# A change to a kernel

A Trainium2 kernel in raw Bass. Each change is traced through the code before it is run; then its result is given, and at the end why.

## The inputs

From the reference program:

~~~python
D_MODEL = 1024
BATCH = 1
SEQ = 256
DEPTH = 2
MEM_LEN = 256
GROUP_WIDTH = D_MODEL // 2
D_MIX = 3 * GROUP_WIDTH
MOBA_HEAD_DIM = 64
MOBA_HEADS = GROUP_WIDTH // MOBA_HEAD_DIM
MOBA_BLOCK = 256
MOBA_TOPK = 3
MOBA_Q_CHUNK = 16
HGRN_HEAD_DIM = 128
HGRN_HEADS = GROUP_WIDTH // HGRN_HEAD_DIM
HGRN_CHUNK = 64
MEM_HEAD_DIM = 128
MEM_HEADS = GROUP_WIDTH // MEM_HEAD_DIM
ROPE_THETA = 500000.0
ROPE_DIM = MOBA_HEAD_DIM // 4
NORM_EPS = 1e-6
IN_COLS = 3 * GROUP_WIDTH + 3 * GROUP_WIDTH + GROUP_WIDTH + D_MIX
CHUNK = 64
RMS_EPS = 1e-6
DN_HEADS = 4
DN_DK = 128
DN_DV = 128
DN_CONV = 4
DN_QKV = 2 * DN_HEADS * DN_DK + DN_HEADS * DN_DV
DN_VAL = DN_HEADS * DN_DV
RET_HEADS = 4
RET_DK = 128
RET_DV = 128
RET_QK = RET_HEADS * RET_DK
RET_VAL = RET_HEADS * RET_DV
ROPE_BASE = 10000.0
GN_EPS = 1e-5
POOL_WINDOWS = (2, 4, 8, 16)
POOL_GROUPS = 4
POOL_GROUP = 128
POOL_WIDTH = POOL_GROUPS * POOL_GROUP
N_BRANCH = 3
D_FF = -(-8 * D_MODEL // (3 * 256)) * 256
def setup_inputs(seed=0):
    out = dict(first_inputs(seed))
    for name, value in second_inputs(seed + 1).items():
        if name != "x":
            out[name + "_2"] = value
    return out
def setup_inputs(seed=0):
    import zlib
    import numpy as np
    out = dict(_drawn_inputs(seed))
    spreads = {}
    factors = {'moba_q_norm': 8.0,
     'moba_k_norm': 8.0,
     'hgrn_o_norm': 3.495,
     'mem_norm_g': 8.0,
     'mem_q_norm': 8.0,
     'mem_k_norm': 8.0,
     'hgrn_lb_logits': 3.122,
     'dn_out_norm_2': 3.759,
     'ret_out_norm_2': 3.28}
    for name, (base, spread) in spreads.items():
        noise = np.random.default_rng([zlib.crc32(name.encode()), seed]).standard_normal(out[name].shape)
        drawn = base * np.exp(spread * noise) if base else spread * noise
        out[name] = __import__('jax').numpy.asarray(drawn.astype(out[name].dtype))
    for name, factor in factors.items():
        out[name] = (out[name] * factor).astype(out[name].dtype)
    return out
~~~

## The kernel

This version passes the check below. Parts that the changes do not touch are left out, as marked.

~~~python
import numpy as np
import concourse.bass as bass
from concourse import mybir
import collections
from contextlib import ExitStack
P = 128
S = 256
TT = S // P
D = 1024
KD = D // P
DEPTH = 2
G = D // 2
MEM = 256
F32_COLS = 512
NH_A, DH_A = 8, 64
NH = 4
# ... lines 17 to 30 left out
CONST_AT = {}
_at = 0
for _n, _w in CONST_WIDTHS:
    CONST_AT[_n] = (_at, _w)
    _at += _w
CONST_COLS = _at
# ... lines 37 to 98 left out
ORDER_1 = [f"xT{i}" for i in range(4)] + ["kmT0", "kmT1"] + ["hg1", "hg2", "ihr"] + [f"hg{n}" for n in range(3, 8)] \
    + ["hg0_0", "hg0_1", "hg8", "qmT0", "qmT1"] + [f"ms{h}" for h in range(4)] + [f"mpt{h}" for h in range(4)] + ["qaT0", "qaT1", "kaT0", "kaT1"] \
# ... lines 101 to 103 left out
ORDER_2 = [f"xT{i}" for i in range(4)] + ["ba", "bat", "cg", "gb0", "gb1"] \
# ... lines 105 to 111 left out
STEP_NO = {s: n for n, s in enumerate(STEPS)}
GROUPS_1 = [("KM", KD), ("VM", KD), ("FH", KD), ("QH", KD), ("IH", KD), ("QM", KD), ("QA", KD), ("KA", KD), ("VA", KD),
            ("Z2", KD), ("Z1", KD), ("Z0", KD), ("O0", 12), ("O1", 12)]
GROUPS_2 = [("RQ", KD), ("RK", KD), ("Q", KD), ("K", KD), ("V", KD), ("RV", KD), ("PU", KD), ("RG", KD), ("DZ", KD)] \
    + [(f"G{j}", KD) for j in (2, 3, 4, 5, 0)] + [(f"BP{j}", NH) for j in range(2)] + [(f"BR{j}", NH) for j in range(2)] \
    + [("G1", KD)] + [(f"BD{j}", NH) for j in range(2)] \
    + [("M0", KD), ("M1", KD)] + [(f"F{j}", KD) for j in range(FF_G)] + [("E0", KF), ("E1", KF)]
GROUPS = [(f"A{l}.{g}", k) for l in range(DEPTH) for g, k in GROUPS_1] + [(f"B{l}.{g}", k) for l in range(DEPTH) for g, k in GROUPS_2]
GROUP_NO = {g: n for n, (g, _) in enumerate(GROUPS)}
BY_COLUMN = {f"A{l}.{g}" for l in range(DEPTH) for g in ("QH", "FH")} \
    | {f"B{l}.{g}" for l in range(DEPTH) for g in ("Q", "K", "V")}
COL_1 = {g: 512 * n for n, g in enumerate(["QA", "KA", "VA", "QH", "FH", "IH", "QM", "Z0", "Z1", "Z2"])}
# ... lines 124 to 126 left out
def weight_units():
    out = []
    for g, (_, k) in enumerate(GROUPS):
# ... lines 130 to 141 left out
SPLIT = SPLIT_A | RING_MIX | {f"B{l}.{g}" for l in range(DEPTH) for g in ["M0", "M1"] + [f"F{j}" for j in range(FF_G)] + ["E0", "E1"]}
STAGED = [f"B{l}.{g}" for l in range(DEPTH) for g in ("RQ", "F0")]
STAGED_UNITS = [u for u, (g, _, _) in enumerate(UNITS) if GROUPS[g][0] in STAGED]
RING_UNITS = [u for u in range(len(UNITS)) if u not in STAGED_UNITS]
RING_AT = {u: n for n, u in enumerate(RING_UNITS)}
MIX_HI = 2
MIX_UNITS = {l: [u for u, (g, _, _) in enumerate(UNITS) if GROUPS[g][0] in RING_MIX and GROUPS[g][0][1] == str(l)] for l in range(DEPTH)}
AHEAD = 2
PART_K = 2
PARTS = [(u, k, min(PART_K, nk - k)) for u, (g, _, nk) in enumerate(UNITS) if GROUPS[g][0] in SPLIT for k in range(0, nk, PART_K)]
# ... lines 152 to 163 left out
def last_unit(group):
    return max(u for u, (g, _, _) in enumerate(UNITS) if g == GROUP_NO[group])
def first_unit(group):
    return min(u for u, (g, _, _) in enumerate(UNITS) if g == GROUP_NO[group])
def mixer_program(nc, w, out):
    F = mybir.dt.float32
    FR = mybir.dt.float32r
# ... lines 171 to 174 left out
    with ctx:
        def sb(name, shape, dt=F):
# ... lines 177 to 187 left out
        const = sb("const", [P, CONST_COLS])
        const_byte = nc.sbuf_base - 4 * CONST_COLS
        assert (const_byte - arena_byte) % (4 * LINE) == 0
# ... lines 191 to 201 left out
        w_ba_parts = sb("w_ba_parts", [P, DEPTH, KD, 16], FR)
        def C(name):
            at, width = CONST_AT[name]
            return const[:, at:at + width]
        ident, upper, ones = C("ident"), C("upper"), C("ones")
# ... lines 207 to 209 left out
        upper_lower = const[:, CONST_AT["upper"][0]:CONST_AT["upper"][0] + 4 * P].rearrange("p (t i) -> p t i", t=2)[:, :, 0:P]
        lower = upper_lower[:, 1]
        assert CONST_AT["causal"][0] == CONST_AT["upper"][0] + 2 * P
        decay_c = C("ret_decay").rearrange("p (b h t) -> p b h t", b=2, h=NH)
        def region(at, *shape):
            n = int(np.prod(shape))
            assert at + n <= ARENA
            v = arena[:, at:at + n]
            if len(shape) == 1:
                return v
            names = "abcd"[:len(shape)]
            return v.rearrange(f"p ({' '.join(names)}) -> p {' '.join(names)}",
                               **{c: s for c, s in zip(names[:-1], shape[:-1])})
        R1 = {g: 1024 * n for n, g in enumerate(["QH", "FH", "IH", "QA", "KA", "VA", "QM", "Z0", "Z1", "Z2", "KM", "VM"])}
# ... lines 224 to 229 left out
        a_qs, a_ks, a_B, a_qm, a_lo, a_km, a_st, a_sto, a_rm = (take(1024), take(1024), take(1024), take(1024), take(1024), take(2048),
                                                                take(1024), take(512), take(1024))
        a_QT, a_KT, a_S, a_PT, a_o, a_hi = take(2048), take(1024), take(3072), take(3072), take(1024), take(2048)
        assert at <= ARENA, at
        mem_hat = region(a_memh, TT, KD, P)
        mem_s = region(a_memT, TT, KD, P)
        dtmp, etmp = region(a_memT, NH, S), region(a_memT + 1024, NH, S)
# ... lines 237 to 243 stand in the diff
        restart = region(a_rm, 1024)
        QT, KT = region(a_QT, NH_A, S), region(a_KT, 4, S)
        sco, prT = region(a_S, NH_A, 384), region(a_PT, NH_A, 384)
        msc, mprT = region(a_S, NH, TT, MEM), region(a_PT, NH, 4, P)
        xs = region(a_S, TT, D)
        sq = region(R1["KA"], 2048)
        o_tmp = region(a_o, TT, G)
# ... lines 251 to 253 left out
        R2 = {g: 1024 * n for n, g in enumerate(names_2)}
# ... lines 255 to 279 left out
        def turn(n):
            v = early_turns[:, (n - 1) * P:n * P] if n < 3 else late_turns[:, (n - 3) * P:(n - 2) * P]
            return v[:, None, :].to_broadcast([P, NH, P])
        xs2 = region(b_e, TT, D)
        sq2 = region(b_e, 2048)
        sg = region(b_tmp, 2, 2, S)
# ... lines 286 to 291 stand in the diff
        mix_hi = [part(f"mix_hi{i}", [b_rst, b_gm][i], UNIT_K, F32_COLS) for i in range(MIX_HI)]
        mix_hT_hi = part("mix_hT_hi", b_tmp, TT, KD, P)
        mix_hT_rest = nc.alloc_sbuf_tensor_at("mix_hT_rest", [P, TT, KD, P], FR, offset=hT_byte)
        first_hi = [part("first_hi0", a_hi, UNIT_K, F32_COLS),
                    nc.alloc_sbuf_tensor_at("first_hi1", [P, UNIT_K, F32_COLS], FR, offset=const_byte + 4 * CONST_AT["cos"][0])]
        assert CONST_AT["ret_decay"][0] - CONST_AT["cos"][0] == UNIT_K * F32_COLS
        out_hi = [part(f"out_hi{i}", at_, UNIT_K, F32_COLS) for i, at_ in enumerate((a_qs, a_km))]
        mem_hi, mem_rest = part("mem_hi", a_PT, TT, KD, P), part("mem_rest", a_memT, TT, KD, P)
# ... lines 300 to 305 stand in the diff
        hid_hi, hid_rest = part("hid_hi", R2["RV"], FF_G, 2, S), part("hid_rest", R2["RV"] + FF_G * 2 * S, FF_G, 2, S)
        assert R2["RV"] + 2 * FF_G * 2 * S <= b_x + 2048 and b_kt + 2048 <= b_qd
        mres = region(R2["Q"], TT, D)
        po_hi, po_rest = part("po_hi", R2["K"], 4, S), part("po_rest", R2["PU"], 4, S)
        ret_hi, ret_rest = part("ret_hi", R2["RV"], TT, 4, P), part("ret_rest", R2["RQ"], TT, 4, P)
        dn_hi, dn_rest = part("dn_hi", R2["RG"], TT, 4, P), part("dn_rest", R2["Q"], TT, 4, P)
        sum_hi = [part(f"sum_hi{j}", R2[f"G{4 + j}"], TT, 4, P) for j in range(2)]
        sum_rest = [part(f"sum_rest{j}", R2[f"G{2 + j}"], TT, 4, P) for j in range(2)]
        staged_at = {"B0.RQ": (a_memh, a_memT), "B1.RQ": (R2["V"], R2["RQ"]), "B0.F0": (R2["RV"], R2["PU"]), "B1.F0": (R2["RV"], R2["PU"])}
        staged_raw = {at_: region(at_, UNIT_K, F32_COLS) for ats in staged_at.values() for at_ in ats}
        staged_rest = {at_: part(f"staged_rest{at_}", at_, UNIT_K, F32_COLS) for at_ in staged_raw}
# ... lines 317 to 326 left out
        gp = ctx.enter_context(nc.psum_tensor("gp", [P, 4, F32_COLS], F))
        mp = ctx.enter_context(nc.psum_tensor("mp", [P, 4, F32_COLS], F))
# ... lines 329 to 342 left out
        def sig(name):
            if name not in named:
                named[name] = sem(name)
            return named[name]
# ... lines 347 to 350 left out
        def bank(step, *dims):
            v = mp[:, STEP_NO[step] % 4]
            if len(dims) == 2:
                n = dims[0] * dims[1]
                return v[:, 0:n].rearrange("p (a b) -> p a b", a=dims[0])
            return v[:, 0:dims[0]] if dims else v
# ... lines 357 to 380 left out
        def rows_of(group, k, t):
# ... lines 382 to 398 left out
            if n[0] == "F":
# ... lines 400 to 422 left out
        def unit_loads(u):
# ... lines 424 to 437 left out
            j = int(n[-1]) if n[0] != "F" else int(n[1:])
# ... lines 439 to 455 left out
        def _(sp):
# ... lines 457 to 462 left out
            for u in range(1, len(UNITS)):
# ... lines 464 to 474 left out
                if u == SLOTS + 1:
# ... lines 476 to 480 left out
                    sp.dma_start(C("inv_freq"), w["shape_constants"][:, CONST_AT["inv_freq"][0]:CONST_COLS]).then_inc(loaded["gain1"], 16)
# ... lines 482 to 486 left out
                if u in STAGED_UNITS:
# ... lines 488 to 491 left out
                    elif l == 0:
                        sp.wait_ge(sig("mem_gained"), 4 + TT)
                        sp.wait_ge(sig("hg_factors"), 9 * DEPTH)
                    else:
                        sp.wait_ge(w_used, halves_until(last_unit(f"B{l - 1}.F{FF_G - 1}")))
# ... lines 497 to 515 left out
        def _(pe):
            state = {"unit": 0, "step": 0}
            def begin(step, *waits):
                n = STEP_NO[step]
                assert n == state["step"], (step, STEPS[state["step"]])
                state["step"] += 1
                if n >= 4:
                    pe.wait_ge(step_read[n % 4], n // 4)
                for wait in waits:
                    pe.wait_ge(*wait)
            def end(ins):
                ins.then_inc(step_done, 1)
            def transposes(step, tiles, *waits):
                begin(step, *waits)
                for j, tile in enumerate(tiles):
                    last = nc.tensor.transpose(bank(step)[:, P * j:P * j + P], tile, ident)
                end(last)
            def split_part(n, t_range, tile_ready=None, terms=(0, 1, 2)):
# ... lines 534 to 542 left out
                if group in BY_COLUMN:
                    h_hi, h_rest = columns_of(group)
                    for k in range(k1, k1 + nk):
                        for c in range(4):
                            o = group_bank(group, c // 2)[:, S * (c % 2):S * (c % 2) + S]
                            for i, (a, b) in enumerate(((hi, h_hi), (hi, h_rest), (rest, h_hi))):
                                last = nc.tensor.matmul(o, a[:, k, P * c:P * c + P], b[:, :, k0 + k, :],
                                                        start=(k0 + k == 0 and c % 2 == 0 and i == 0),
                                                        stop=(k0 + k == KD - 1 and i == 2), skip_group_check=True)
                else:
                    for t in t_range:
                        if tile_ready is not None:
                            pe.wait_ge(*tile_ready(t))
                        for k in range(k1, k1 + nk):
                            kk = k0 + k
                            s_hi, s_rest = rows_of(group, kk, t)
                            for i in terms:
                                a, b = ((s_hi, hi), (s_hi, rest), (s_rest, hi))[i]
                                last = nc.tensor.matmul(group_bank(group, t), a, b[:, k, :],
                                                        start=(kk == k_first and i == 0), stop=(kk == k_last and i == 2))
                return last
# ... lines 564 to 575 left out
            def split_tail(count, between={}, signal=True, banks_of=None, rows=None):
                first = state["unit"]
                state["unit"] += count
                for t in range(TT):
                    for u in range(first, first + count):
# ... lines 581 to 594 left out
                        for n in range(parts_until(u - 1), parts_until(u)):
                            if (t, u - first, "halfway") in between and n > parts_until(u - 1):
                                between[t, u - first, "halfway"]()
                            last = split_part(n, (t,), terms=(2,) if rounded_first else (0, 1, 2))
                            if t == TT - 1:
                                last.then_inc(w_used, 1)
                        if t == 0 and signal and GROUPS[g][0][3:] in ("M0", "O0") and u == last_unit(GROUPS[g][0]):
                            last.then_inc(sig("first_half"), 1)
                    if t == 0 and signal:
                        last.then_inc(sig("first_tile"), 1)
# ... lines 605 to 630 left out
            begin("colM", (loaded["gain0"], 16))
            end(nc.tensor.transpose(bank("colM")[:, 0:16], small[0:16, 0:P], ident[0:16, 0:16]))
# ... lines 633 to 638 left out
            def columns():
                begin("colA", (loaded["rows"], 16 * 5))
                end(nc.tensor.transpose(bank("colA")[:, 0:COL_A_ROWS], small[0:COL_A_ROWS, 0:P], ident[0:COL_A_ROWS, 0:COL_A_ROWS]))
                begin("colB", (loaded["rows_b"], 16 * (1 + len(COL_B))))
                end(nc.tensor.transpose(bank("colB")[:, 0:COL_B_ROWS], small[0:COL_B_ROWS, P:2 * P], ident[0:COL_B_ROWS, 0:COL_B_ROWS]))
# ... lines 644 to 652 left out
            for l in range(DEPTH):
# ... lines 654 to 668 left out
                    split_units(s(g), 2)
                def hg_quad(step, keys, queries):
                    for h in range(NH):
                        last = nc.tensor.matmul(bank(step)[:, P * h:P * h + P], keys(h), queries(h), start=True, stop=True)
                    end(last)
                def hg_level(n):
# ... lines 675 to 684 stand in the diff
                    end(nc.tensor.matmul(bank(s("ihr")), flip, reg("A", "IH")[:, 1, :], start=True, stop=True))
                def scores(h):
                    begin(s(f"sc{h}"), read_out(s("kaT0")), read_out(s("kaT1")), read_out(s("qaT0")), read_out(s("qaT1")))
                    b = bank(s(f"sc{h}"))
                    nc.tensor.matmul(b[:, 0:P], QT[:, h, 0:P], KT[:, h // 2, 0:P], start=True, stop=True)
                    end(nc.tensor.matmul(b[:, P:3 * P], QT[:, h, P:S], KT[:, h // 2, :], start=True, stop=True))
                km3 = reg("A", "KM").rearrange("p t (h m) -> p t h m", h=NH)
                def mem_scores():
                    for h in range(NH):
                        begin(s(f"ms{h}"), read_out(s("kmT0")), read_out(s("kmT1")), read_out(s("qmT0")), read_out(s("qmT1")))
                        for t in range(TT):
                            last = nc.tensor.matmul(bank(s(f"ms{h}"), TT, MEM)[:, t, :].rearrange("p (a b) -> p a b", a=TT),
                                                    reg("A", "QM")[:, t, P * h:P * h + P], km3[:, :, h, :], start=True, stop=True)
                        end(last)
# ... lines 699 to 701 left out
                def mem_values():
                    for t in range(TT):
                        begin(s(f"om{t}"), *[read_out(s(f"mpt{h}")) for h in range(4)])
                        pe.wait_ge(group_read[GROUP_NO[s("VM")] % 2], GROUP_NO[s("VM")] // 2 + 1)
                        for h in range(NH):
                            for st in range(TT):
                                last = nc.tensor.matmul(bank(s(f"om{t}"))[:, P * h:P * h + P], mprT[:, h, 2 * t + st, :],
                                                        reg("A", "VM")[:, st, P * h:P * h + P], start=(st == 0), stop=(st == 1))
                        end(last)
                def hg_values():
                    for t in range(TT):
                        begin(s(f"hgo{t}"), read_out(s("hg0_0")), read_out(s("hg0_1")), read_out(s("hg8")), read_out(s("ihr")))
                        for h in range(NH):
# ... lines 715 to 717 left out
                            last = nc.tensor.matmul(o, hst[:, t, h, :], reg("A", "IH")[:, t, P * h:P * h + P], start=(t == 0), stop=True)
                        end(last)
# ... lines 720 to 723 left out
                def attn_values():
                    for t in range(TT):
                        begin(s(f"oa{t}"), *[read_out(s(f"pt{h}")) for h in range(4, 8)])
                        pe.wait_ge(group_read[GROUP_NO[s("VA")] % 2], GROUP_NO[s("VA")] // 2 + 1)
                        for h in range(8):
                            for st in range(t + 1):
                                last = nc.tensor.matmul(bank(s(f"oa{t}"))[:, DH_A * h:DH_A * (h + 1)],
                                                        prT[:, h, (t + st) * P:(t + st + 1) * P],
                                                        reg("A", "VA")[:, st, DH_A * h:DH_A * (h + 1)], start=(st == 0), stop=(st == t))
                        end(last)
# ... lines 734 to 747 left out
                for n, g in enumerate(("QM", "QA", "QA", "KA", "KA", "VA", "VA")):
# ... lines 749 to 785 left out
            for l in range(DEPTH):
# ... lines 787 to 791 left out
                begin(s("ba"), (sig("ba_split"), 1))
                for k in range(KD):
                    for i, h_part in enumerate((mix_hT_hi, mix_hT_rest)):
                        last = nc.tensor.matmul(bank(s("ba"), TT, P)[0:16], w_ba_parts[:, l, k, :], h_part[:, :, k, :],
                                                start=(k == 0 and i == 0), stop=(k == KD - 1 and i == 1))
                end(last)
                split_units(s("Q"), 1)
                begin(s("bat"), read_out(s("ba")))
                for t in range(TT):
                    last = nc.tensor.transpose(bank(s("bat"))[:, 16 * t:16 * t + 16], ba_rows[0:16, P * t:P * t + P], ident[0:16, 0:16])
                end(last)
                split_units(s("Q"), 1)
                split_units(s("K"), 1)
                begin(s("cg"), (sig("gates_ready"), l + 1), (loaded["lower"], 16))
# ... lines 806 to 812 stand in the diff
                        last = nc.tensor.matmul(bank(s(f"gb{t}"))[:, P * h:P * h + P], gbc[:, NH * t + h, :], upper if t == 0 else lower[:, ::-1], start=True, stop=True)
                    end(last)
                split_units(s("K"), 1)
                split_units(s("V"), 2)
                split_units(s("RV"), 2)
                split_units(s("PU"), 1)
# ... lines 819 to 827 left out
                for n in ("mm", "at"):
                    for t in range(TT):
                        begin(s(f"{n}{t}"), read_out(s(f"kT{t}")))
                        for h in range(NH):
                            k_t = kT[:, t, h, :]
                            right = conv[:, h, t * P:t * P + P] if n == "at" else k_t[:, ::-1] if t == 1 else k_t
                            last = nc.tensor.matmul(bank(s(f"{n}{t}"))[:, P * h:P * h + P], k_t, right, start=True, stop=True)
                        end(last)
                split_units(s("DZ"), 1)
                def quad(step, lhs, rhs, *waits):
                    begin(step, *waits)
                    for h in range(NH):
                        last = nc.tensor.matmul(bank(step)[:, P * h:P * h + P], lhs(h), rhs(h), start=True, stop=True)
                    end(last)
# ... lines 842 to 850 left out
                def retention_scores():
                    for i, (jt, it) in enumerate(((0, 0), (0, 1), (1, 1))):
                        quad(s(f"rs{i}"), lambda h: reg("B", "RK")[:, jt, P * h:P * h + P], lambda h: reg("B", "RQ")[:, it, P * h:P * h + P],
                             *[read_out(s(f"{n}{t}")) for n in ("rqT", "rkT") for t in range(TT)])
                def retention_values():
                    for t in range(TT):
                        begin(s(f"ro{t}"), *[read_out(s(f"rs{i}")) for i in range(3)])
                        for h in range(NH):
# ... lines 859 to 861 left out
                            last = nc.tensor.matmul(o, (rst[:, 0, h, :], rst_late[:, h, :])[t], reg("B", "RV")[:, t, P * h:P * h + P],
                                                    start=(t == 0), stop=True)
                        end(last)
                def pool_means():
                    pu = reg("B", "PU")
                    for i in range(2):
                        begin(s(f"pm{i}"), (loaded["const2"], 16))
                        for q in range(2):
# ... lines 870 to 873 left out
                            last = nc.tensor.matmul(o[:, P:S], pu[:, 1, P * g:P * g + P], band[:, g, 2, :], start=False, stop=True)
                        end(last)
                def pool_mix():
                    for i in range(2):
                        begin(s(f"py{i}"), read_out(s(f"pm{i}")), (loaded["early"], 16 * (l + 1)))
                        for q in range(2):
                            last = nc.tensor.matmul(bank(s(f"py{i}"), 2, S)[:, q, :], pw[:, 2 * i + q, :], mx[:, 2 * i + q, :], start=True, stop=True)
                        end(last)
# ... lines 882 to 912 left out
                begin(s("vn1"))
# ... lines 914 to 918 left out
                for h in range(NH):
                    last = nc.tensor.matmul(bank(s("vn1"))[:, P * h:P * h + P], wT_[:, h, :], ss_[:, h, :], start=False, stop=(h == NH - 1),
                                            skip_group_check=True)
                end(last)
# ... lines 923 to 926 left out
                begin(s("do1"), read_out(s("vn1")))
                for h in range(NH):
                    nc.tensor.matmul(bank(s("do1"))[:, P * h:P * h + P], qd[:, h, :], ss_[:, h, :], start=True, stop=False)
                    last = nc.tensor.matmul(bank(s("do1"))[:, P * h:P * h + P], atT[:, 1, h, :], vn[:, 1, h, :], start=False, stop=True)
                end(last)
# ... lines 932 to 971 left out
        def _(act):
# ... lines 973 to 987 left out
            def round_weights(count):
                while rounded[0] < count:
# ... lines 990 to 1016 left out
                    nc.scalar.activation(rounded_part(u)[:, k:k + nk, :], raw_of(u)[:, k:k + nk, :], ACT.Copy)\
# ... lines 1018 to 1024 left out
            def round_memory(t, q):
                act.wait_ge(sig("mem_gained"), 2 * t + q + 1)
                nc.scalar.activation(mem_hi[:, t, 4 * q:4 * q + 4, :], mem_s[:, t, 4 * q:4 * q + 4, :], ACT.Copy).then_inc(sig("mem_rounded"), 1)
# ... lines 1028 to 1041 left out
            for i in range(4):
                t, q = divmod(i, 2)
                nc.scalar.activation(mem_hat[:, t, 4 * q:4 * q + 4, :], bank(f"memT{i}", 4, P), ACT.Copy)\
                    .then_inc(step_read[STEP_NO[f"memT{i}"] % 4], 1)
            for l in range(DEPTH):
# ... lines 1047 to 1049 left out
                def evacuate(step, dst, src, scale=1.0):
                    act.wait_ge(*computed(s(step)))
                    nc.scalar.activation(dst, src, ACT.Copy, scale=scale).then_inc(step_read[STEP_NO[s(step)] % 4], 1)
                def y_rounded(j):
                    for t in range(TT):
                        act.wait_ge(*computed(s(f"yT{2 * j + t}")))
                        scale = 1.0 if j != 1 else col_b("ho_g", l)
                        nc.scalar.activation(gated_hi[j][:, t], bank(s(f"yT{2 * j + t}"), 4, P), ACT.Copy, scale=scale).then_inc(sig("y_rounded"), 1)
# ... lines 1058 to 1091 left out
                for t in range(TT):
                    act.wait_ge(*read_out(s(f"xT{2 * t}")))
                    act.wait_ge(*read_out(s(f"xT{2 * t + 1}")))
                    nc.scalar.activation(first_hT_hi[:, t], hT[:, t], ACT.Copy).then_inc(sig("first_rounded"), 1)
# ... lines 1096 to 1109 left out
                nc.scalar.activation(ks.rearrange("p (b c) s -> p b (c s)", b=2), group_banks(s("FH")), ACT.Sigmoid, scale=-1.0)
# ... lines 1111 to 1120 left out
                move(s("QH"), ACT.Silu, dst=qs.rearrange("p (b c) s -> p b (c s)", b=2))
# ... lines 1122 to 1125 left out
                    nc.scalar.activation(dtmp, dtmp, ACT.Ln, bias=1.0).then_inc(sig("hg_lb_ln"), 1)
                round_until(10)
                move(s("IH"))
                round_until(11)
                level_exp(1)
# ... lines 1131 to 1136 stand in the diff
                        move(s(g))
                    if n == 3:
                        act.wait_ge(*taken(s("QM")))
                        nc.scalar.activation(qm_sq, heads(reg("A", "QM")), ACT.Square).then_inc(sig("qm_squared"), 1)
                    if n == 5:
# ... lines 1142 to 1155 left out
                for t in range(TT):
                    st = s(f"qaT{t}")
                    act.wait_ge(*computed(st))
                    nc.scalar.activation(QT[0:64, 0:8:2, t * P:t * P + P], bank(st, 4, P)[0:64], ACT.Copy)
                    nc.scalar.activation(QT[64:128, 1:8:2, t * P:t * P + P], bank(st, 4, P)[64:128], ACT.Copy).then_inc(step_read[STEP_NO[st] % 4], 1)
# ... lines 1161 to 1177 left out
                if l + 1 < DEPTH:
                    act.wait_ge(*computed(s("oa1")))
                    for t in range(TT):
                        act.wait_ge(sig("mem_gained"), 4 + t + 1)
                        nc.scalar.activation(mem_hi[:, t], mem_s[:, t], ACT.Copy).then_inc(sig("mem_rounded"), 1)
# ... lines 1183 to 1189 left out
            def h_round(prefix, gain, t, dst):
                for i in (2 * t, 2 * t + 1):
                    st = f"{prefix}{i}"
                    act.wait_ge(*computed(st))
                    for k in range(4):
                        ins = nc.scalar.activation(dst[:, t, 4 * (i % 2) + k, :], bank(st, 4, P)[:, k, :], ACT.Copy,
                                                   scale=gain[:, 4 * (i % 2) + k:4 * (i % 2) + k + 1])
                    ins.then_inc(sig("h_rounded"), 1)
            for l in range(DEPTH):
# ... lines 1199 to 1239 left out
                def evacuate(step, dst, src, scale=1.0):
                    act.wait_ge(*computed(s(step)))
                    nc.scalar.activation(dst, src, ACT.Copy, scale=scale).then_inc(step_read[STEP_NO[s(step)] % 4], 1)
                taps = cols[:, COL_A_ROWS + 48 * l:COL_A_ROWS + 48 * (l + 1)].rearrange("p (w k) -> p w k", w=4)
                for i, g in enumerate(("RQ", "RK")):
# ... lines 1245 to 1261 left out
                for j, g in enumerate("QKV"):
                    round_until(2 * j + 7)
                    act.wait_ge(*summed(s(g)))
                    for k in range(4 * j, 4 * j + 4):
                        nc.scalar.activation(cT3[:, k, :], group_bank(s(g), (k % 4) // 2)[:, S * (k % 2):S * (k % 2) + S], ACT.Copy,
# ... lines 1267 to 1337 left out
                for t in range(TT):
                    act.wait_ge(*computed(s(f"oT_d{t}")))
                    nc.scalar.activation(dn_hi[:, t], bank(s(f"oT_d{t}"), 4, P), ACT.Copy, scale=col_b("do_g", l)).then_inc(sig("dn_rounded"), 1)
                move(s("G1"), ACT.Sigmoid)
                round_until(36)
                def round_sum(j):
                    for t in range(TT):
                        act.wait_ge(*computed(s(f"yT{2 * j + t}")))
                        nc.scalar.activation(sum_hi[j][:, t], bank(s(f"yT{2 * j + t}"), 4, P), ACT.Copy).then_inc(sig("sum_rounded"), 1)
# ... lines 1347 to 1352 left out
                def turned(j):
                    act.wait_ge(*computed(s(f"fh{j}")))
                    nc.scalar.activation(hid_hi[:, j], bank(s(f"fh{j}"), 2, S), ACT.Copy).then_inc(sig("turned"), 1)
                for j in range(FF_G):
                    round_weights(parts_until(last_unit(s(f"F{j}")) + AHEAD))
                    if j > 1:
                        turned(j - 2)
                    act.wait_ge(*summed(s(f"F{j}")))
                    if j == 0:
                        act.wait_ge(sig("x_normed"), 2 * (DEPTH + 2 * l + 1) + TT)
                    for t in range(TT):
                        ins = nc.scalar.activation(sg[:, j % 2, t], group_bank(s(f"F{j}"), t)[:, 0:S], ACT.Silu, scale=row_scale[:, t:t + 1])
# ... lines 1365 to 1374 left out
        def _(dve):
            chain = [0]
            def v(ins):
                chain[0] += 1
                ins.then_inc(v_chain, 1)
                dve.wait_ge(v_chain, chain[0])
# ... lines 1381 to 1383 left out
            def mul(o, i0, i1):
                return nc.vector.tensor_tensor(o, i0, i1, ALU.mult)
            def add(o, i0, i1):
                return nc.vector.tensor_tensor(o, i0, i1, ALU.add)
            def sub(o, i0, i1):
                return nc.vector.tensor_tensor(o, i0, i1, ALU.subtract)
# ... lines 1390 to 1400 left out
            def weight_rests(count):
                while halved[0] < count:
                    u, k, nk = PARTS[halved[0]]
                    dve.wait_ge(w_rounded, halved[0] + 1)
                    sub(rest_of(u)[:, k:k + nk, :], raw_of(u)[:, k:k + nk, :], rounded_part(u)[:, k:k + nk, :].bitcast(F))\
# ... lines 1406 to 1418 left out
            def copy(o, i):
                return nc.vector.tensor_copy(o, i)
            nc.vector.memset(idle_rows[:, :].bitcast(F), 0.0).then_inc(sig("idle_rows"), 1)
            v(nc.vector.memset(minus_half[:, :], -0.5))
            dve.wait_ge(*computed("colM"))
            evac(copy(cols[:, 0:16], bank("colM", 16)), "colM")
# ... lines 1425 to 1428 left out
            def rest_of_memory(t, q):
                dve.wait_ge(sig("mem_rounded"), 2 * q + t + 1)
                sub(mem_rest[:, t, 4 * q:4 * q + 4, :], mem_s[:, t, 4 * q:4 * q + 4, :], mem_hi[:, t, 4 * q:4 * q + 4, :].bitcast(F))\
# ... lines 1432 to 1459 left out
                v(nc.vector.scalar_tensor_tensor(co, red, -1.0, red, ALU.mult, ALU.min))
                nc.vector.tensor_scalar(co, co, float(np.pi / 2), None, ALU.add).then_inc(sig("angles"), 1)
            def zeros():
                dve.wait_ge(sig("rot_ready"), 1)
                v(copy(rot[:, :, 2:4, :], rot[:, :, 0:2, :]))
# ... lines 1465 to 1470 stand in the diff
                evac(mul(dst, bank(step, 4, P), src_gain[:, :, None].to_broadcast([P, 4, P])), step)
            def norm_tile(n, t, dst, meanwhile=None):
                dve.wait_ge(sig("x_sq"), 2 * n + t + 1)
                asked = ask(small[:, 360 + t:361 + t], 1, 1.0 / D, 1e-6)
                if meanwhile is not None:
# ... lines 1476 to 1479 left out
            def h_rest(prefix, gain, t, hi, rest):
                for i in (2 * t, 2 * t + 1):
# ... lines 1482 to 1484 left out
                    for k in range(4):
                        c = 4 * (i % 2) + k
                        ins = nc.vector.scalar_tensor_tensor(rest[:, t, c, :], bank(st, 4, P)[:, k, :], gain[:, c:c + 1],
                                                             hi[:, t, c, :].bitcast(F), ALU.mult, ALU.subtract)
                    evac(ins, st)
            def next_rows(t, n, upcoming, rows_out):
# ... lines 1491 to 1498 left out
                if late_scale and t == 1:
                    dve.wait_ge(sig("x_sq"), 2 * n + TT)
                    r = given(ask(small[:, 360:362], TT, 1.0 / D, 1e-6))
                    copy(row_scale, r).then_inc(sig("x_normed"), TT)
# ... lines 1503 to 1505 left out
            def memory_rests():
                for t in range(TT):
                    dve.wait_ge(sig("mem_rounded"), 4 + t + 1)
                    sub(mem_rest[:, t], mem_s[:, t], mem_hi[:, t].bitcast(F)).then_inc(sig("mem_scaled"), TT)
            for l in range(DEPTH):
# ... lines 1511 to 1516 left out
                if l == 0:
# ... lines 1518 to 1521 left out
                    evac(copy(cols[:, 16:COL_A_ROWS], bank("colA", COL_A_ROWS)[:, 16:COL_A_ROWS]), "colA")
                    dve.wait_ge(*computed("colB"))
                    evac(copy(cols[:, COL_A_ROWS:], bank("colB", COL_B_ROWS)), "colB")
# ... lines 1525 to 1534 left out
                for t in range(TT):
                    dve.wait_ge(sig("first_rounded"), TT * l + t + 1)
                    sub(first_hT_rest[:, t], hT[:, t], first_hT_hi[:, t].bitcast(F)).then_inc(sig("first_split"), 1)
                if l == 0:
                    r = rstd(small[:, 364:366], 2, 1.0 / D, 1e-6)
                    copy(small[:, 504:506], r).then_inc(sig("mem_rstd"), 1)
# ... lines 1541 to 1554 left out
                if l == 0:
                    zeros()
                    dd, e = small[:, 480:488], small[:, 488:496]
                    v(sub(dd[:, 0:4], col("lb", 1), col("lb", 0)))
                    v(sub(dd[:, 4:8], col("lb", 0), col("lb", 1)))
# ... lines 1560 to 1566 left out
                if l > 0:
                    v(sub(lb_gap, lbs[:, 4:8], lbs[:, 0:4]))
# ... lines 1569 to 1582 left out
                nc.vector.tensor_tensor_scan(cum.rearrange("p h s -> p (h s)"), restart, etmp.rearrange("p h s -> p (h s)"),
                                             0.0, ALU.mult, ALU.add).then_inc(sig("hg_factors"), 1)
                dve.wait_ge(sig("hg_factors"), 9 * l + 1)
                def diff(n):
                    m = 2 ** (n - 1)
                    ends = cum.rearrange("p h (c i) -> p h c i", i=64)[:, :, :, 63:64].rearrange("p h c o -> p h (c o)")
                    if n <= 6:
                        b = cum.rearrange("p h (b m) -> p (h b) m", m=2 * m)
                        dv = dtmp.rearrange("p h (b m) -> p (h b) m", m=2 * m)
                        sub(dv, b, b[:, :, m - 1:m].to_broadcast([P, 1024 // (2 * m), 2 * m])).then_inc(sig("hg_diff"), 1)
                    else:
                        c4 = cum.rearrange("p h (c i) -> p (h c) i", i=64)
                        d4 = dtmp.rearrange("p h (c i) -> p (h c) i", i=64)
                        if n == 7:
                            v(copy(d4[:, 1::2, :], c4[:, 1::2, :]))
                            sub(d4[:, 0::2, :], c4[:, 0::2, :], c4[:, 0::2, 63:64].to_broadcast([P, 8, 64])).then_inc(sig("hg_diff"), 1)
                        else:
# ... lines 1600 to 1603 left out
                            v(copy(d5[:, :, 2, :], c5[:, :, 2, :]))
                            v(add(d5[:, :, 3, :], c5[:, :, 3, :], c5[:, :, 2, 63:64].to_broadcast([P, NH, 64])))
                            v(sub(d5[:, :, 1, :], c5[:, :, 1, :], c5[:, :, 1, 63:64].to_broadcast([P, NH, 64])))
                            sub(d5[:, :, 0, :], c5[:, :, 0, :], two.to_broadcast([P, NH, 64])).then_inc(sig("hg_diff"), 1)
                def products(n):
                    q2, k2 = qmul[n % 2], kmul[n % 2]
                    dve.wait_ge(sig("hg_exp"), 8 * l + n)
                    if n == 8:
                        v(mul(k2, ks[:, :, 0:P], etmp[:, :, 0:P]))
                        mul(q2, qs[:, :, P:S], etmp[:, :, P:S]).then_inc(sig("hg_factors"), 1)
                    else:
# ... lines 1615 to 1618 left out
                        for dst, src, right in ((k2, ks, False), (q2, qs, True)):
# ... lines 1620 to 1623 left out
                        ins.then_inc(sig("hg_factors"), 1)
                    dve.wait_ge(sig("hg_factors"), 9 * l + n + 1)
                def collect(n):
                    st = s(f"hg{n}")
                    dve.wait_ge(*computed(st))
                    if n == 8:
                        evac(copy(hst_off, bank(st, NH, P)), st)
# ... lines 1631 to 1634 left out
                def collect_tile(t):
                    dst = hst[:, 0] if t == 0 else hst[:, 1, :, ::-1]
                    v(nc.vector.copy_predicated(dst, over_heads(upper if t == 0 else first_lower), both_st))
                    st = s(f"hg0_{t}")
# ... lines 1639 to 1653 left out
                def y_rest(j):
                    for t in range(TT):
                        st = s(f"yT{2 * j + t}")
                        dve.wait_ge(sig("y_rounded"), 6 * l + 2 * (2 - j) + t + 1)
                        if j == 1:
                            evac(nc.vector.scalar_tensor_tensor(gated_rest[j][:, t], bank(st, 4, P), col_b("ho_g", l),
                                                                gated_hi[j][:, t].bitcast(F), ALU.mult, ALU.subtract), st)
                        else:
                            evac(sub(gated_rest[j][:, t], bank(st, 4, P), gated_hi[j][:, t].bitcast(F)), st)
# ... lines 1663 to 1665 left out
                    first_half_rests(11)
                diff(1)
                if l > 0:
                    for h in range(NH):
                        ins = nc.vector.tensor_scalar(ks[:, h], ks[:, h], lbs[:, 8 + h:9 + h], None, ALU.mult)
                    v(ins)
# ... lines 1672 to 1678 stand in the diff
                    diff(n)
                    if n < 8:
                        first_half_rests(10 + n)
                    if n > 2:
# ... lines 1683 to 1688 stand in the diff
                asked = ask(small[:, 420:428], 8, 1.0 / P, 1e-6)
                dve.wait_ge(sig("qk_sq"), 2 * l + 1)
                qk = region(R1["QA"], 32, DH_A)
                v(nc.vector.tensor_reduce(small[:, 428:444], qk_sq[:, 0:1024].rearrange("p (n d) -> p n d", n=16), X, ALU.add))
                asked_q = ask(small[:, 428:444], 16, 1.0 / DH_A, 1e-6, 8)
                collect(7)
# ... lines 1695 to 1720 left out
                v(sub(x1, x1, tb))
# ... lines 1722 to 1793 left out
            for l in range(DEPTH):
# ... lines 1795 to 1835 left out
                def convolve(j):
                    dve.wait_ge(*group_in("QKV"[j]))
                    for d in (1, 2, 3):
                        if d > 1:
                            v(ins)
                        for k in range(4 * j, 4 * j + 4):
                            ins = nc.vector.scalar_tensor_tensor(cT3[:, k, d:], xT3[:, k, 0:S - d], taps[:, 3 - d, k:k + 1], cT3[:, k, d:],
# ... lines 1843 to 1862 left out
                copy(gbc, gates[:, :, None].to_broadcast([P, 8, P])).then_inc(sig("gates_ready"), 1)
# ... lines 1864 to 1866 left out
                dve.wait_ge(*computed(s("cg")))
# ... lines 1868 to 1929 left out
                for n in range(len(LEVELS)):
# ... lines 1931 to 1967 left out
                    if n == 4:
# ... lines 1969 to 1974 left out
                        for i in range(2):
                            dve.wait_ge(sig("po_rounded"), 2 * l + i + 1)
                            for q in range(2):
                                ins = nc.vector.scalar_tensor_tensor(po_rest[:, 2 * i + q, :], bank(s(f"py{i}"), 2, S)[:, q, :],
# ... lines 1979 to 2010 left out
                for t in range(TT):
                    st = s(f"oT_r{t}")
                    dve.wait_ge(sig("ret_rounded"), 2 * l + t + 1)
                    for q in range(4):
                        ins = nc.vector.scalar_tensor_tensor(ret_rest[:, t, q, :], bank(st, 4, P)[:, q, :], col_b("ret_g", l)[:, q:q + 1],
# ... lines 2016 to 2055 left out
                for j in range(FF_G):
# ... lines 2057 to 2063 left out
                    for t in range(TT):
                        ins = nc.vector.scalar_tensor_tensor(sg[:, j % 2, t], group_bank(n, t)[:, S:2 * S], row_scale[:, t:t + 1],
# ... lines 2066 to 2103 left out
~~~

## The check

Each version is built for the chip and then run in the instruction-level simulator with its race detector on. The run must end, and the outputs must be finite and agree with the reference within bounds. A version can fail by a data race, a semaphore race, a deadlock, NaN or inf, wrong values, a read of memory that it has not written, or a refusal by the build. The simulator fills memory that was never written with NaN and refuses most reads of bytes that still belong to an earlier tile. The race detector takes semaphore waits and drains, with what follows from them, as order. Queue order serves between TensorE's matmuls and transposes, except in the row-tile case below; on another engine it does not order a compute instruction's write after an earlier compute instruction's read, whatever the distance. It also counts as data races, when nothing orders them, two engines on one PSUM bank and 32-partition quadrant, reads included; two matmuls from different row tiles of one tiling mode into one bank and quadrant; and two Pool instructions in which different Q7 cores both read or both write the same 16 partitions, the cores being counted from each operand's start partition. A wait on an engine's compute instruction covers its earlier compute instructions. Most reads of SBUF or PSUM bytes last written under another tensor's name are refused, padding included.

## Change 1, to the kernel above

~~~diff
--- before.py
+++ after.py
@@ -237,7 +237,7 @@
         qs, ks, cum = region(a_qs, NH, S), region(a_ks, NH, S), region(a_B, NH, S)
         qmul = [region(a_qm + 512 * i, NH, P) for i in range(2)]
         kmul = [region(a_km + 512 * i, NH, P) for i in range(2)]
-        ks_back = region(a_km + 1024, NH, P)
+        diag = region(a_o, NH, S)
         flips, both_st = region(a_lo, 2 * P), region(a_lo + 2 * P, NH, P)
         first_lower, flip = flips[:, 0:P], flips[:, P:2 * P]
         hst, hst_off = region(a_st, TT, NH, P), region(a_sto, NH, P)
@@ -286,6 +286,7 @@
         def part(name, at, *shape):
             assert at + int(np.prod(shape)) <= ARENA
             return nc.alloc_sbuf_tensor_at(name, [P, *shape], FR, offset=arena_byte + 4 * at)
+        ones_r = nc.alloc_sbuf_tensor_at("ones_r", [P, P], FR, offset=const_byte + 4 * CONST_AT["ones"][0])
         idle_rows = part("idle_rows", a_o, F32_COLS)
         wt_rest = nc.alloc_sbuf_tensor_at("wt_rest", [P, SLOTS, UNIT_K, F32_COLS], FR, offset=wt_byte)
         wt_hi = [part(f"wt_hi{i}", [b_x + 2048, b_c + 1024, b_ml, b_kt][i], UNIT_K, F32_COLS) for i in range(SLOTS)]
@@ -300,6 +301,7 @@
         first_hT_hi = part("first_hT_hi", R1["QH"], TT, KD, P)
         final_hi = part("final_hi", R1["QH"], UNIT_K, F32_COLS)
         first_hT_rest = nc.alloc_sbuf_tensor_at("first_hT_rest", [P, TT, KD, P], FR, offset=hT_byte)
+        diag_hi, diag_rest = part("diag_hi", a_km + 1024, NH, S), part("diag_rest", a_o, NH, S)
         gated_hi = [part(f"gated_hi{j}", R1[g], TT, 4, P) for j, g in enumerate(("QA", "VM", "QM"))]
         gated_rest = [part(f"gated_rest{j}", R1[f"Z{j}"], TT, 4, P) for j in range(3)]
         hT_hi, hT_rest = part("hT_hi", R2["V"], TT, KD, P), part("hT_rest", R2["RQ"], TT, KD, P)
@@ -675,10 +677,12 @@
                     begin(s(f"hg{n}"), (sig("hg_factors"), 9 * l + n + 1))
                     hg_quad(s(f"hg{n}"), lambda h: kmul[n % 2][:, h, :], lambda h: qmul[n % 2][:, h, :])
                 def hg_diagonals():
-                    begin(s("hg0_0"), (sig("hg_factors"), 9 * l + 1))
-                    hg_quad(s("hg0_0"), lambda h: ks[:, h, 0:P], lambda h: qs[:, h, 0:P])
-                    begin(s("hg0_1"), (sig("hg_factors"), 9 * l + 3))
-                    hg_quad(s("hg0_1"), lambda h: ks_back[:, h, :], lambda h: qs[:, h, S - 1:P - 1:-1])
+                    for t in range(TT):
+                        begin(s(f"hg0_{t}"), (sig("diag_split"), l + 1))
+                        for i, d in enumerate((diag_hi, diag_rest)):
+                            last = nc.tensor.matmul(bank(s(f"hg0_{t}"), NH, P), ones_r[:, :], d[:, :, 0:P] if t == 0 else d[:, :, S - 1:P - 1:-1],
+                                                    start=(i == 0), stop=(i == 1))
+                        end(last)
                 def flip_values():
                     begin(s("ihr"), (loaded["flips"], 16))
                     pe.wait_ge(group_read[GROUP_NO[s("IH")] % 2], GROUP_NO[s("IH")] // 2 + 1)
@@ -806,7 +810,7 @@
                 gcol = small[:, 0:8]
                 nc.tensor.matmul(bank(s("cg"))[:, 0:4], upper, gcol[:, 0:4], start=True, stop=True)
                 nc.tensor.matmul(bank(s("cg"))[:, 4:8], lower, gcol[:, 4:8], start=True, stop=True)
-                end(nc.tensor.matmul(bank(s("cg"))[:, 8:16], ones, gcol, start=True, stop=True))
+                end(nc.tensor.matmul(bank(s("cg"))[:, 8:16], ones_r[:, :].bitcast(F), gcol, start=True, stop=True))
                 for t in range(TT):
                     begin(s(f"gb{t}"), (sig("gates_ready"), l + 1))
                     for h in range(NH):
@@ -1131,6 +1135,9 @@
                 for n, g in ((2, None), (3, "QM"), (4, None), (5, "QA"), (6, None), (7, "KA"), (8, None)):
                     round_until(10 + n)
                     level_exp(n)
+                    if n == 2:
+                        act.wait_ge(sig("diag_ready"), l + 1)
+                        nc.scalar.activation(diag_hi[:, :, :], diag, ACT.Copy).then_inc(sig("diag_rounded"), 1)
                     if n == 3:
                         evacuate("ihr", reg("A", "IH")[:, 1, :], bank(s("ihr")))
                     if g is not None:
@@ -1465,6 +1472,7 @@
                 dve.wait_ge(loaded["const"], 16 * 2)
                 dve.wait_ge(loaded["ba"], 16 * DEPTH)
                 v(copy(w_ba_parts[:, :, :, 0:8], w_ba[:, :, :, :]))
+                v(nc.vector.memset(ones_r[:, :].bitcast(F), 1.0))
                 sub(w_ba_parts[:, :, :, 8:16], w_ba[:, :, :, :], w_ba_parts[:, :, :, 0:8].bitcast(F)).then_inc(sig("ba_split"), 1)
             def normed_T(step, src_gain, dst):
                 dve.wait_ge(*computed(step))
@@ -1672,7 +1680,7 @@
                 first_half_rests(11)
                 products(1)
                 rests_until(11)
-                v(copy(ks_back, ks[:, :, S - 1:P - 1:-1]))
+                mul(diag, ks, qs).then_inc(sig("diag_ready"), 1)
                 if l == 0:
                     dve.wait_ge(loaded["flips"], 16)
                 for n in range(2, 9):
@@ -1683,6 +1691,9 @@
                         collect(n - 2)
                     products(n)
                     rests_until(10 + n)
+                    if n == 2:
+                        dve.wait_ge(sig("diag_rounded"), l + 1)
+                        sub(diag_rest[:, :, :], diag, diag_hi[:, :, :].bitcast(F)).then_inc(sig("diag_split"), 1)
                 dve.wait_ge(sig("qm_squared"), l + 1)
                 qm = heads(reg("A", "QM"))
                 v(nc.vector.tensor_reduce(small[:, 420:428], qm_sq, X, ALU.add))
~~~

### Trace

1. The hunks, in order.
- `ks_back` goes; `diag` is an arena view at `a_o`, shape [P, 4, 256].
- `ones_r`: a new float32r tensor [P, P] over the bytes of `const`'s "ones" columns.
- `diag_hi` at `a_km + 1024` and `diag_rest` at `a_o`, both float32r, [P, 4, 256].
- `hg_diagonals`: two accumulating matmuls per tile, `ones_r` against `diag_hi` and `diag_rest`, waiting on `diag_split`.
- Step `cg`: the third matmul reads `ones_r.bitcast(F)` in place of `ones`.
- ScalarE, n == 2: waits `diag_ready`, copies `diag` to `diag_hi`, increments `diag_rounded`.
- `zeros()`: VectorE memset of `ones_r` to 1.0.
- VectorE: `mul(diag, ks, qs)` replaces the copy into `ks_back`.
- VectorE, n == 2: waits `diag_rounded`, writes `diag_rest`, increments `diag_split`.

2. Space. `a_km` is `take(2048)`. `kmul[0]` and `kmul[1]` hold offsets 0 to 1023, and `diag_hi` holds 1024 to 2047, so it fits exactly. `a_o` is `take(1024)` and 4 × 256 = 1024. No new bytes are allocated.

3. Operands. The output `bank(step, NH, P)` is 512 fp32 columns, one bank. The moving operand is [128, 4, 128], 512 elements. `S - 1:P - 1:-1` runs 255 down to 128, 128 elements. Both inputs are float32r, as in `split_part`, and all three new tensors are written by a compute engine, none by DMA. Is a negative step legal on a float32r moving operand? The Trainium skill does not say; the old reversed operand was plain float32. This stays a risk of refusal. `start=(i == 0)` clears the bank's bits once, the first matmul writes all 512 columns, and the second adds.

4. Values. The old bank held `sum_d ks[d,h,i] * qs[d,h,j]` at row i, column j. The new bank holds `sum_d ks[d,h,j] * qs[d,h,j]` in every row. The two agree on the diagonal, and for t = 1 column j is token 255 − j in both. The read of the bank in `collect_tile` is left out; the printed name `hg_diagonals` points to a diagonal pick. The hi and rest parts add up to `diag` to near fp32 precision.

5. Semaphore counts. `diag_ready`, `diag_rounded` and `diag_split` each get one increment per layer from one instruction, and the waits are 1 at l = 0 and 2 at l = 1. The removed waits are `hg_factors` at 9l+1 and 9l+3. TensorE no longer reads `ks` or `qs` in these steps, so nothing depended on them there.

6. Deadlock? VectorE issues `mul(diag…)` after `products(1)` and `rests_until(11)`. ScalarE reaches its wait after `round_until(12)` and `level_exp(2)`, which needs `diff(2)`, later on VectorE than the multiply. VectorE waits `diag_rounded` after `products(2)`, which already waited `hg_exp` ≥ 8l+2, so ScalarE's next instruction is the copy. TensorE formerly waited for 9l+3, the end of `products(2)`, at `hg0_1`; now `hg0_0` waits slightly past it. Between lies `rests_until(12)`, which needs parts ScalarE rounded in `round_until(12)`. Whether its left-out body needs TensorE progress beyond `hg0_0` is unseen; `ORDER_1` puts `hg0_0` after `hg7`, far later, so no cycle is visible.

7. `ones_r` and the name rule. The memset follows `dve.wait_ge(loaded["const"], 16 * 2)`, so it lands after the constant load if that count covers "ones"; the load lines are left out. The `v` wait orders it before `ba_split` and before `diag_split`, which `hg0_0` waits on. From then on a read through `ones` is refused. The one printed reader, in `cg`, is changed. Does another view reach those bytes? `upper_lower` slices 4P columns from "upper", and `[:, :, 0:P]` selects upper and upper + 2P, which the assertion names "causal". `first_hi1` covers "cos" up to "ret_decay"; the place of "ones" is in left-out lines.

8. `diag` against earlier users of `a_o`. At l = 0, `idle_rows` lies there: a VectorE memset, then TensorE reads that are left out. If those precede the projection matmuls, the chain FH group, sigmoid, `hg_exp`, `products(1)` orders them before the multiply. At l = 1 the earlier user is `o_tmp` of layer 0, finished before the end of that layer's output projection, on which layer 1's `ks` depends. A TensorE read of `idle_rows` after the multiply would be refused; none is printed.

9. Inputs of the multiply. `products(1)` ends with `dve.wait_ge(sig("hg_factors"), 9 * l + 2)`, covering the `v(ins)` scaling of `ks` at l = 1. `products(1)` reads `qs` after waiting `hg_exp` ≥ 8l+1, and `level_exp(1)` follows the `QH` Silu on ScalarE, which closes the `qs` read.

10. In-place `sub(diag_rest, diag, diag_hi)`. It overwrites the bytes ScalarE read; `diag_rounded` ≥ l+1 orders that read first, and through `diag_ready` also the multiply. The input is read under the arena name, which last wrote it. Output and input cover identical elements, the form of `sub(mem_rest[:, t], mem_s[:, t], …)`, so no partial overlap arises.

11. `diag_hi` against `out_hi[1]`. With 2048 columns it spans all of `a_km`, where `ks_back` took only 1024 to 1535. At l = 1, ScalarE's copy follows layer 0's TensorE reads of `out_hi[1]` through the FH group of layer 1. The next ScalarE write of `out_hi[1]` must follow TensorE's `hg0_t` reads. The old `hg0_1` already read `ks_back` in the same tensor's bytes, so a wait on TensorE past `hg0_1` had to exist; it covers the new reads. The earlier ScalarE write of `diag_hi` against a later ScalarE write needs order too, and `diag_rounded`, `diag_split` and the TensorE step supply it.

12. `o_tmp` written after TensorE's read of `diag_rest`. Its writers are left out. They evacuate `om`, `hgo` or `oa` steps. `hgo` waits `read_out(s("hg0_1"))`, and `ORDER_1` places `ms` and `mpt`, on which `om` waits, after `hg0_1`. A wait on those TensorE steps covers the earlier matmuls. A remaining doubt is `qm_sq` or `qk_sq`, whose regions are unseen: `qm_sq` is written at n == 3, and on `a_o` it would collide with `diag_rest`. Nothing printed places it there.

13. Neighbours. The multiply has lost the `v` wait, but the next VectorE work, `diff(2)`, touches `cum` and `dtmp` only. After the subtraction comes `diff(3)`, also disjoint. The ScalarE copy touches neither `etmp` nor `dtmp`.

14. Weighing. No printed line shows a certain fault. The possible ones rank as follows: a build refusal of the reversed float32r operand or of the memset-written `ones_r`, then a stale-name read of "ones" or `idle_rows` in left-out lines, then a clash on `a_o`. The riskiest new access is the overwrite of `diag` by `diag_rest`, closed by `dve.wait_ge(sig("diag_rounded"), l + 1)`. The version is expected to pass.

Verdict before the run: it passes the check (chance of passing: 62 in 100).

### Result

The version passed the check. It also gave the right result on a Trainium2 chip.

## Why change 1 passed

A near version read memory that it had not written, or went out of bounds:

~~~text
RuntimeError: Attempt to read data for sbuf tensor const (id: 10) accessed memory that's potentially conflicting with
  - ones_r_49 (line 289, 
~~~

From that version to this one:

~~~diff
--- before.py
+++ after.py
@@ -811,5 +811,5 @@
                 nc.tensor.matmul(bank(s("cg"))[:, 0:4], upper, gcol[:, 0:4], start=True, stop=True)
                 nc.tensor.matmul(bank(s("cg"))[:, 4:8], lower, gcol[:, 4:8], start=True, stop=True)
-                end(nc.tensor.matmul(bank(s("cg"))[:, 8:16], ones, gcol, start=True, stop=True))
+                end(nc.tensor.matmul(bank(s("cg"))[:, 8:16], ones_r[:, :].bitcast(F), gcol, start=True, stop=True))
                 for t in range(TT):
                     begin(s(f"gb{t}"), (sig("gates_ready"), l + 1))
~~~

The most fragile place is the aliasing of `ones_r` onto `const`. It is allocated at `const_byte + 4 * CONST_AT["ones"][0]`, the bytes of `ones`, and `zeros()` rewrites them with `v(nc.vector.memset(ones_r[:, :].bitcast(F), 1.0))`. The deciding rule comes from the check: most reads of SBUF or PSUM bytes last written under another tensor's name are refused. After the memset those bytes belong to `ones_r`.

The near version kept `ones`, a view of `const`, as the stationary operand of the third matmul in step `cg`. Its message names both tensors: a read of "sbuf tensor const" conflicting with `ones_r_49`. The message gives no instruction, but the `cg` line is the only difference between the two versions. This version reads `ones_r[:, :].bitcast(F)` there, under the name that wrote last. Before the change there was no `ones_r`, and that kernel passes the check, so its read through `ones` was accepted.

The memset comes before that read: its `v` wait precedes the increment of `ba_split`, and TensorE passes `begin(s("ba"), (sig("ba_split"), 1))` before `cg`. The bytes likely hold 1.0 under either name, so the near version would likely be right on a chip (not run).

The in-place write of `diag_rest` over `diag` is ordered after ScalarE's read by `dve.wait_ge(sig("diag_rounded"), l + 1)`.

The trace in hindsight. Step 7 decided it: it applied the name rule to `ones_r` and saw that the printed reader in `cg` had been moved. Step 14 ranked the `diag_rest` overwrite as the riskiest access; the near version points to the `ones` alias instead.



The pass settles the reversed float32r operand (built, and right on the chip), the memset-written `ones_r`, any unseen reader of `ones` or `idle_rows`, and a clash of `qm_sq` or `qk_sq` on `a_o`.

Steps 4, 6, 7, 8, 11 and 12 rested on left-out lines. Step 11 inferred an unseen wait. Step 6 placed `hg0_0` from `ORDER_1`, without the lines that call `hg_diagonals`.

To carry over. When a change allocates a new tensor over bytes of an existing one and writes them under the new name, list every later reader of those bytes, including those in distant steps, and check that each reads through the name that wrote last.
